# Bidirectional retention with Fourier mixing, adaptive modulation and gated output projection

A Trainium2 kernel in Tile, and a series of changes to it. Each change is traced through the code, then its result is given.

The kernel normalises and modulates the input, projects it chunk by chunk (16 chunks of 128 rows) and parks keys, values, queries, states and gates in DRAM tiles such as `d_st`, `d_q` and `d_rg`. A Fourier branch, built from Strassen-like products and DFT classes, gives `yfs`; the generator `retention` walks the chunks backwards, carrying `state["Sb"]`, and gives `yT`. The query projection `q_all` is a generator resumed by `fill`, so its matmuls fill gaps on the tensor engine; `wo_steps` prepares the output weights through `pull` in the same way. `pair_step` multiplies two chunks at a time with `Wo`, and `o_fin` normalises, gates, adds the residual and stores to `out`. Tile dependencies and slot releases of the pools (`unit` 20, `w2` 16, `w4` 4, `ps` 8) order the engines.

## The inputs

The reference program's inputs, by name, type and shape:

~~~text
x: float32 [1, 2048, 1024]
c: float32 [1, 1024]
ctx: float32 [1, 256, 1024]
c_ctx: float32 [1024]
w_ada: float32 [1, 1024, 3072]
b_ada: float32 [1, 3072]
g_pre: float32 [1, 1024]
g_post: float32 [1, 1024]
w_in: float32 [1, 1024, 3072]
w_fourier: float32 [1, 4, 128, 128]
decay_logit: float32 [1, 2, 4]
ret_gn_gain: float32 [1, 512]
w_out: float32 [1, 1024, 1024]
~~~

## The kernel

This version passes the check below. Parts that the changes do not touch are left out, as marked.

~~~python
import math
from contextlib import ExitStack
import numpy as np
import concourse.bass as bass
import concourse.tile as tile
from concourse import mybir
from concourse._compat import with_exitstack
F32 = mybir.dt.float32
F32R = mybir.dt.float32r
AF = mybir.ActivationFunctionType
ALU = mybir.AluOpType
P = 128
DM = 1024
SEQ = 2048
CTX = 256
KT = DM // P
NH = 4
NCH = SEQ // P
NT = SEQ // 256
EPS = 1e-6
QK_SCALE = float(P) ** -0.5
RH = 1.0 / math.sqrt(2.0)
@with_exitstack
def hymba_kernel(ctx: ExitStack, tc: tile.TileContext, a: dict, out: bass.AP):
    nc = tc.nc
    cst = ctx.enter_context(tc.tile_pool(name="cst", bufs=1))
    units = ctx.enter_context(tc.tile_pool(name="units", bufs=20))
    w4 = ctx.enter_context(tc.tile_pool(name="w4", bufs=4))
    w2 = ctx.enter_context(tc.tile_pool(name="w2", bufs=16))
    w1 = ctx.enter_context(tc.tile_pool(name="w1", bufs=2))
    st2 = ctx.enter_context(tc.tile_pool(name="st2", bufs=3))
    sml = ctx.enter_context(tc.tile_pool(name="sml", bufs=3))
    psp = ctx.enter_context(tc.tile_pool(name="psp", bufs=8, space=bass.MemoryType.PSUM))
    drm = ctx.enter_context(tc.tile_pool(name="drm", bufs=1, space=bass.MemoryType.DRAM))
    def unit(shape, dt, name):
        return units.tile(shape, dt, tag="unit", name=name)
    def wk(shape, name, dt=F32):
        return w2.tile(shape, dt, tag="w2", name=name)
    def ps(name, shape=(P, 512)):
        return psp.tile(list(shape), F32, tag="ps", name=name)
    def lo_of(dst, src, hi):
        nc.vector.tensor_tensor(out=dst, in0=src, in1=hi.bitcast(F32), op=ALU.subtract)
    def tt(dst, x, y, op):
        nc.vector.tensor_tensor(out=dst, in0=x, in1=y, op=op)
    mm = nc.tensor.matmul
    dl = cst.tile([P, 8], F32, name="dl")
    cidx = cst.tile([P, 4], F32, name="cidx")
    vec = cst.tile([P, 46], F32, name="vec")
# ... lines 49 to 51 left out
    ident = cst.tile([P, P], F32, name="ident")
    mhalf = cst.tile([P, 8], F32, name="mhalf")
    nc.vector.memset(mhalf, -0.5)
    eps = cst.tile([P, 1], F32, name="eps")
    nc.vector.memset(eps, EPS)
    def rsqrt(dst, src, n, scale):
        t = sml.tile([P, 8], F32, tag="rs", name="rs")
        nc.gpsimd.tensor_scalar(out=t[:, :n], in0=src, scalar1=scale, scalar2=EPS,
                                op0=ALU.mult, op1=ALU.add)
        nc.gpsimd.tensor_tensor(out=dst, in0=t[:, :n], in1=mhalf[:, :n], op=ALU.pow)
    shift, scal = [], []
    x_tiles = {}
    def x_load_t(t):
        xt = unit([P, KT, 256], F32, f"xtx{t}")
        nc.sync.dma_start(out=xt, in_=a["xT"][t])
        x_tiles[t] = xt
    def x_load_k(t):
        xks = []
        for b in range(2):
            xks.append(w4.tile([P, DM], F32, tag="w4", name="xk"))
# ... lines 72 to 74 left out
    def x_stats(t, xks):
        rstd = sml.tile([P, 2], F32, tag="rstd", name="rstd")
        ssum = sml.tile([P, 2], F32, tag="ssum", name="ssum")
# ... lines 78 to 82 left out
    def x_norm_rows(xt, rstd):
        pr = prs[0] = ps("pr", (P, 256))
        for b in range(2):
            nc.tensor.transpose(pr[:, b * P:(b + 1) * P],
                                rstd[:, b:b + 1].to_broadcast([P, P]), ident)
    def x_norm_mul(xt, rstd):
        pr = prs.pop(0)
        nc.vector.tensor_tensor(out=xt, in0=xt, in1=pr.unsqueeze(1).to_broadcast([P, KT, 256]),
                                op=ALU.mult)
# ... lines 92 to 105 left out
    def w_units(nm):
        return [unit([P, 2, 2, 512], F32R, f"{nm}{u}") for u in range(4)]
# ... lines 108 to 121 left out
    def proj_kt(o, hi, lo, tok, wu, kt, first, last):
        whi, wlo = wu[kt // 2][:, 0, kt % 2, :], wu[kt // 2][:, 1, kt % 2, :]
        mm(o, hi[:, kt, tok], whi, start=first, stop=False)
        mm(o, hi[:, kt, tok], wlo, start=False, stop=False)
        mm(o, lo[:, kt, tok], whi, start=False, stop=last)
    def proj(o, hi, lo, tok, wu):
        for kt in range(KT):
            proj_kt(o, hi, lo, tok, wu, kt, kt == 0, kt == KT - 1)
    def hb(t4):
        return t4.unsqueeze(2).to_broadcast([P, NH, P])
    def cs_load(c):
        cs = w1.tile([P, 3, 64], F32, tag="cs", name="cs")
        nc.sync.dma_start(out=cs, in_=a["rot"][c])
        return cs
    def rotary(src, cs, eng=nc.gpsimd):
        ra = wk([P, NH, P], "ka")
        rb = wk([P, NH, 2, 64], "kb")
        s4 = src.rearrange("p (h a f) -> p h a f", h=NH, a=2)
        tt(ra.rearrange("p h (a f) -> p (h a) f", a=2), src.rearrange("p (h f) -> p h f", f=64),
           cs[:, 0, :].unsqueeze(1).to_broadcast([P, 2 * NH, 64]), ALU.mult)
        tt(rb, s4[:, :, ::-1, :], cs[:, 1:3, :].unsqueeze(1).to_broadcast([P, NH, 2, 64]),
           ALU.mult)
        eng.tensor_tensor(out=ra, in0=ra, in1=rb.rearrange("p h a f -> p h (a f)"), op=ALU.add)
        return ra
    def k_decays(kr):
        kf = wk([P, NH, P], "kf")
        kb = wk([P, NH, P], "kb")
        nc.gpsimd.tensor_tensor(out=kf, in0=kr, in1=hb(KF), op=ALU.mult)
        nc.gpsimd.tensor_tensor(out=kb, in0=kr, in1=hb(KB), op=ALU.mult)
        return kf, kb
    def kv_products(kf, kb, v):
        pf, pb = ps("pkvf"), ps("pkvb")
        for dst, kk in ((pf, kf), (pb, kb)):
            for h in range(NH):
                mm(dst[:, h * P:(h + 1) * P], kk[:, h, :], v[:, h, :], start=True, stop=True)
        return pf, pb
    def scan(dst, prev, add, off):
        for h in range(NH):
            part = add(h) if callable(add) else add[:, h * P:(h + 1) * P]
            nc.vector.scalar_tensor_tensor(
                out=dst[:, h, :], in0=prev[:, h, :], scalar=CD[:, off + h:off + h + 1],
                in1=part, op0=ALU.mult, op1=ALU.add)
# ... lines 164 to 189 left out
    def flat(t):
        return t.rearrange("p h d -> p (h d)")
# ... lines 192 to 194 left out
    lg = cst.tile([P, 8], F32, name="lg")
    dk = cst.tile([P, 24], F32, name="dk")
    KF, KB, CD, QF, QB = (dk[:, i:j] for i, j in ((0, 4), (4, 8), (8, 16), (16, 20), (20, 24)))
    GG = cst.tile([P, DM], F32, name="GG")
    LNQ = math.log(QK_SCALE)
    lnq = cst.tile([P, 1], F32, name="lnq")
    nc.gpsimd.memset(lnq, LNQ)
    xt0 = [unit([P, KT, 256], F32, f"xt0{i}") for i in range(2)]
    def x0_load(i, src):
        for q in range(0, KT, 4):
            nc.sync.dma_start(out=xt0[i][:, q:q + 4], in_=src[:, q:q + 4])
    def x0_sq(i, q, on_dve=False):
# ... lines 207 to 209 left out
        if on_dve:
            tt(o, x, x, ALU.mult)
        else:
            nc.scalar.activation(o, x, AF.Square)
    def x0_add(i, x, y, n=2):
        s_ = sq0[i]
        tt(s_[:, x:x + n], s_[:, x:x + n], s_[:, y:y + n], ALU.add)
    def x0_sum(i, n=1):
        p1 = ps("pss", (P, 2))
        for b in range(2):
            for k in range(n):
                mm(p1[:, b:b + 1], sq0[i][:, k, b * P:(b + 1) * P], ones[:, 0:1], start=(k == 0),
                   stop=(k == n - 1))
        ssum = sml.tile([P, 2], F32, tag="ssum", name="ssum")
        rstd = sml.tile([P, 2], F32, tag="rstd", name="rstd")
        nc.scalar.activation(ssum, p1, AF.Identity, scale=1.0 / DM, bias=eps)
        nc.gpsimd.tensor_tensor(out=rstd, in0=ssum, in1=mhalf[:, :2], op=ALU.pow)
        return rstd
    def x0_rows(rstd):
        pr = ps("pr", (P, 256))
        for b in range(2):
            nc.tensor.transpose(pr[:, b * P:(b + 1) * P],
                                rstd[:, b:b + 1].to_broadcast([P, P]), ident)
        rb.append(pr)
    def x0_copy(i):
        r = wk([P, 256], "prs")
        nc.scalar.copy(r, rb[i])
        rb[i] = r
    sq0 = {}
    ada, raws = {}, {}
    def load_ada(kt):
        ada[kt] = unit([P, 2, KT, P], F32, "ada")
        nc.sync.dma_start(out=ada[kt], in_=a["ada_ss"][kt])
    def load_raw(kt, behind=None):
        raws[kt] = w4.tile([P, 2, 512], F32, tag="w4", name="wraw")
        if behind is not None:
            nc.gpsimd.tensor_copy(raws[kt][:, 0, 0:1], behind)
        nc.sync.dma_start(out=raws[kt], in_=a["w_in"][kt * P:(kt + 1) * P, 1536:2560]
                          .rearrange("p (k n) -> p k n", k=2))
    csil = cst.tile([P, 2, KT], F32, name="csil")
    csil32 = wk([P, KT, 32], "csil32")
    gb = cst.tile([P, KT], F32, name="gb")
    m_all = [sml.tile([P, 2, 2], F32, tag=f"m{kt}", name=f"m{kt}", bufs=1) for kt in range(KT)]
# ... lines 253 to 262 left out
    def ada_cols(kt):
# ... lines 264 to 269 left out
        nc.vector.tensor_scalar(out=m[:, :, 0], in0=pm[:, 0, :],
                                scalar1=b2_col[:, kt, 0:1], scalar2=None, op0=ALU.add)
    def w_hi(kt, js=(0, 1)):
        for j in js:
            wu = (wk_u, wv_u)[j]
            nc.scalar.copy(wu[kt // 2][:, 0, kt % 2, :], raws[kt][:, j, :])
    def w_lo(kt, eng, js=(0, 1)):
        raw = raws[kt]
        for j in js:
            wu = (wk_u, wv_u)[j]
            hi, lo = wu[kt // 2][:, 0, kt % 2, :], wu[kt // 2][:, 1, kt % 2, :]
            eng.tensor_tensor(out=lo, in0=raw[:, j, :], in1=hi.bitcast(F32), op=ALU.subtract)
    def mod_z(i, kt):
        z = xt0[i][:, kt, :]
        nc.vector.scalar_tensor_tensor(out=z, in0=z, scalar=m_all[kt][:, 1 - i, 1:2], in1=rb[i],
                                       op0=ALU.mult, op1=ALU.mult)
    def mod_hi(i, kt):
        z = xt0[i][:, kt, :]
        nc.scalar.activation(hl0[i][0][:, kt, :], z, AF.Identity, bias=m_all[kt][:, 1 - i, 0:1])
    def mod_sh(kt):
        z = xt0[1][:, kt, :]
        nc.scalar.activation(z, z, AF.Identity, bias=m_all[kt][:, 0, 0:1])
    def mod_lo(i, kt):
        z, sh = xt0[i][:, kt, :], m_all[kt][:, 1 - i, 0:1]
        hi, lo = hl0[i][0][:, kt, :].bitcast(F32), hl0[i][1][:, kt, :]
        nc.vector.scalar_tensor_tensor(out=lo, in0=z, scalar=sh, in1=hi, op0=ALU.add,
                                       op1=ALU.subtract)
    def first_mm(i, kt, js=(0, 1)):
        hi, lo = hl0[i]
        for wu, acc in [((wk_u, pk), (wv_u, pv))[j] for j in js]:
            for b in range(2):
                proj_kt(acc[2 * i + b], hi, lo, slice(b * P, (b + 1) * P), wu, kt,
                        kt == 0, kt == KT - 1)
    ENG = mybir.EngineType
# ... lines 304 to 311 left out
    e, z, z2, hp = [sml.tile([P, 8], F32, tag=f"ldec{i}", name=f"ldec{i}", bufs=1)
# ... lines 313 to 343 left out
    def keep_warm(n):
        pd = ps("pd", (P, P))
        for _ in range(n):
            nc.tensor.transpose(pd, ident, ident)
    ENG = mybir.EngineType
    d_h = [drm.tile([P, KT, 256], F32, name=f"d_h{t}") for t in range(NT)]
    d_hl = [drm.tile([P, 2, KT, 256], F32, name=f"d_hl{t}") for t in range(NT)]
    d_wq = drm.tile([4, P, 2, 2, 512], F32, name="d_wq")
    d_q = [drm.tile([P, 512], F32, name=f"d_q{c}") for c in range(NCH)]
    d_t = [{n: drm.tile([2, P, 2, 512], F32, name=f"d_{w}{n}") for n in ns}
           for w, ns in (("f", ("T1", "T2", "T3", "T4")),
                         ("o", ("T1", "T2", "T3", "T4")))]
    d_st = [drm.tile([P, 4, 512], F32, name=f"d_st{c}") for c in range(NCH)]
    d_rg = [drm.tile([P, 512], F32, name=f"d_rg{c}") for c in range(NCH)]
    hls = {}
    def h_store(t, xt):
        nc.sync.dma_start(out=d_h[t], in_=xt)
    def hl_store(t, hl):
        for i in range(2):
            nc.sync.dma_start(out=d_hl[t][:, i], in_=hl[i].bitcast(F32))
# ... lines 364 to 372 left out
    def x_tile(t):
        x_load_t(t)
        x_stats(t, x_load_k(t))
    state = {"Sf": None, "Sb": None}
    def ctx_states():
        Sb = st2.tile([P, NH, P], F32, tag="S", name="Sb")
        kb0 = None
        for b in range(2):
            pf, pb = kv_products(*ckv[b])
            Sn = st2.tile([P, NH, P], F32, tag="S", name="Sf")
            if b == 0:
                nc.scalar.copy(flat(Sn), pf)
                kb0 = wk([P, 512], "kb0")
                nc.scalar.copy(kb0, pb)
            else:
                scan(Sn, state["Sf"], pf, 0)
                kb1 = wk([P, NH, P], "kb1")
                nc.scalar.copy(flat(kb1), pb)
                scan(Sb, kb1, kb0, NH)
            state["Sf"] = Sn
        state["Sb"] = Sb
    def kv_tail1(c, kr, v, kf, kb):
        pt = ps("pkT")
# ... lines 396 to 400 left out
    def kv_tail2(c, kr, v, kf, kb):
        Sf = state["Sf"]
        nc.sync.dma_start(out=d_st[c][:, 2, :], in_=flat(Sf))
        pkv = kv_both(kf, kb)
        Sn = st2.tile([P, NH, P], F32, tag="S", name="Sf")
        scan(Sn, Sf, lambda h: pkv[h // 2][:, h % 2, 0, :], 0)
        state["Sf"] = Sn
        kbs = wk([P, NH, P], "kbs")
        for j in range(2):
# ... lines 410 to 412 left out
    FB = [(0, 8), (4, 12), (2, 10), (6, 14), (1, 9), (5, 13), (3, 11), (7, 15)]
    hraw, hcs = {}, {}
    def h_raw(t):
        hraw[t] = []
        for c in FB[t]:
            n = slice(c % 2 * P, c % 2 * P + P)
            for r in range(2):
                hr = wk([P, 4, P], f"hr{t}")
                nc.sync.dma_start(out=hr, in_=d_h[c // 2][:, 4 * r:4 * r + 4, n])
                hraw[t].append(hr)
    def hl_split(dst, x):
        nc.scalar.copy(dst[:, 0], x)
        lo_of(dst[:, 1], x, dst[:, 0])
    def h_comb(t):
        a11, a12, a21, a22 = hraw.pop(t)
        A = hcs[t] = {}
        s1, s2 = wk([P, 4, P], "hs1"), wk([P, 4, P], "hs2")
        for n in ("A11", "A12", "S2"):
            A[n] = w4.tile([P, 2, 4, P], F32R, tag="w4", name=n)
        for n in ("S1", "S3"):
            u = unit([P, 2, 2, 4, P], F32R, n)
            A[n], A["A22" if n == "S1" else "S4"] = u[:, 0], u[:, 1]
        hl_split(A["A11"], a11)
        hl_split(A["A12"], a12)
# ... lines 437 to 446 left out
    def b_load(src, i):
        raw = w4.tile([P, 2, 512], F32, tag="w4", name="braw")
        nc.sync.dma_start(out=raw, in_=src[i])
        return raw
    def b_split(n, i, raw):
        if i == 0:
            Bw[n] = [unit([P, 2, 2, 512], F32R, f"{n}{j}") for j in range(2)]
        hl_split(Bw[n][i], raw)
    def quarter(w, col, r, g):
        x = a[w][r * 512:r * 512 + 512, col + 512 * g:col + 512 * g + 512]
        return x.rearrange("(i k p) n -> i p k n", k=2, p=P)
    def b_src(n):
        if n[0] == "B":
            return quarter("w_in", 0, int(n[1]) - 1, int(n[2]) - 1)
        return d_t[0][n]
    def b_op(n):
        for i in range(2):
            b_split(n, i, b_load(b_src(n), i))
# ... lines 465 to 484 left out
    def wq_op(u):
        raw = w4.tile([P, 2, 512], F32, tag="w4", name="wraw")
        nc.sync.dma_start(out=raw, in_=a["w_in"][u * 256:(u + 1) * 256, 1024:1536]
                          .rearrange("(k p) n -> p k n", p=P))
        hi = w4.tile([P, 2, 512], F32R, tag="w4", name="wqh")
        nc.scalar.copy(hi, raw)
        nc.sync.dma_start(out=d_wq[u][:, 0], in_=hi.bitcast(F32))
        lo = w4.tile([P, 2, 512], F32R, tag="w4", name="wql")
        lo_of(lo, raw, hi)
        nc.sync.dma_start(out=d_wq[u][:, 1], in_=lo.bitcast(F32))
    def kr_of(p1, c):
        return rotary(p1, cs_load(c))
    d_dec = drm.tile([P, 3, NH, P], F32, name="d_dec")
    def decay_tables():
# ... lines 499 to 501 left out
        for h in range(NH):
            lf, lb = lg[:, h:h + 1], lg[:, NH + h:NH + h + 1]
            for t, i, d, b in zip(tabs_, (0, 2, 3, 1), (lf, lf, lb, lb), (lnq, lnq, lnq, 0.0)):
                nc.scalar.activation(t[:, h, :], idx[:, i, :], AF.Exp, scale=d, bias=b)
        nc.gpsimd.tensor_tensor(out=tabs_[0], in0=tabs_[0], in1=tabs_[3], op=ALU.mult)
        for i in range(3):
            nc.sync.dma_start(out=d_dec[:, i], in_=tabs_[i])
    def v_of(p2, c):
        v = wk([P, NH, P], "v")
        nc.scalar.copy(flat(v), p2)
        nc.sync.dma_start(out=d_st[c][:, 1, :], in_=flat(v))
        return v
    def rg_of(p3, c, q=nc.sync):
        rg = wk([P, 512], "rg")
        nc.scalar.activation(rg, p3, AF.Silu)
        q.dma_start(out=d_rg[c], in_=rg)
    ckv, xk2 = [], []
    pend = []
    def first_tile():
        hi, lo = hl0[1]
        accs(2, pv)
        for b in range(2):
            proj(pv[2 + b], hi, lo, slice(b * P, (b + 1) * P), wv_u)
        for j in range(KT):
            w_split(wr_u, j, wr_raw[j], eng=gp_ if j in (1, 3) else nc.vector,
                    part=(0, 1) if j > 1 else (1,))
            if j in (0, 1, 3, 4):
                b = j // 3
                kv = wk([P, NH, P], "vc" if j in (1, 4) else "kc")
                nc.scalar.copy(flat(kv), (pv if j in (1, 4) else pk)[b])
                if j in (1, 4):
                    ckv[b] = (ckv[b], kv)
                else:
                    ckv.append(kv)
            if j == 1:
# ... lines 537 to 543 left out
        def gate(b, kts):
            for kt in kts:
                proj_kt(p3, hi, lo, slice(b * P, (b + 1) * P), wr_u, kt, kt == 0, kt == KT - 1)
        gate(0, range(KT))
        x_stats(1, xk1)
        x_norm_rows(*x_tiles[1])
        krv = [(rotary(pk[2 + b], css[b]), v_of(pv[2 + b], b)) for b in range(2)]
        x_norm_mul(*x_tiles[1])
        xt = x_tiles.pop(1)[0]
# ... lines 553 to 568 left out
    C, X = slice(1, 2), slice(0, 1)
    def accs(n, acc):
        acc += [ps(f"p0{len(acc)}") for _ in range(n)]
    def prep(i, kt):
        mod_z(i, kt)
        mod_hi(i, kt)
        mod_lo(i, kt)
    def w_prep(kt):
        for j in range(2):
            w_hi(kt, (j,))
            w_lo(kt, nc.vector, (j,))
    with tc.manual_schedule(engines={ENG.PE, ENG.DVE, ENG.Activation, ENG.Pool, ENG.SP}):
# ... lines 581 to 623 left out
        for kt in range(1, KT + 1):
# ... lines 625 to 633 left out
            if kt == 1:
                r1 = x0_sum(1, 2)
                ada_cols(2)
                x0_rows(r1)
                x0_copy(1)
                prep(0, 2)
# ... lines 640 to 665 left out
    def gate_acc(kt):
        wa = w4.tile([P, DM], F32, tag="w4", name="wag")
        nc.sync.dma_start(out=wa, in_=a["ada_g"][kt * P:(kt + 1) * P, :])
        if kt == 0:
            nc.vector.tensor_scalar(out=GG, in0=wa, scalar1=csil[:, 0, kt:kt + 1], scalar2=None,
                                    op0=ALU.mult)
        else:
            nc.vector.scalar_tensor_tensor(out=GG, in0=wa, scalar=csil[:, 0, kt:kt + 1], in1=GG,
                                           op0=ALU.mult, op1=ALU.add)
    gfs = []
    def gate_prep():
        gfs.append(wk([P, P], "ones"))
        nc.vector.memset(gfs[0], 1.0)
        for j in range(2):
            js = slice(j * 512, (j + 1) * 512)
            gfs.append((wk([P, 512], "bg"), wk([P, 512], "gpost")))
            for x, n in zip(gfs[-1], ("b_gate", "g_post")):
                nc.sync.dma_start(out=x, in_=a[n][:, js].to_broadcast([P, 512]))
    def gate_fin():
        ones = gfs[0]
        for j in range(2):
            js = slice(j * 512, (j + 1) * 512)
            bg_, gp = gfs[1 + j]
            pg = ps("pg")
            mm(pg, ones, GG[:, js], start=True, stop=True)
            tt(bg_, pg, bg_, ALU.add)
            tt(GG[:, js], bg_, gp, ALU.mult)
    def k_part(c, hi, lo, tok):
        p1 = ps("pk")
        proj(p1, hi, lo, tok, wk_u)
        return kr_of(p1, c)
    def v_part(c, hi, lo, tok):
        p2 = ps("pv")
        proj(p2, hi, lo, tok, wv_u)
        return v_of(p2, c)
    def rg_part(c, hi, lo, tok):
        p3 = ps("pr")
        proj(p3, hi, lo, tok, wr_u)
        rg_of(p3, c)
# ... lines 705 to 710 left out
    for t in range(1, NT - 1):
        hi, lo = hls.pop(t)
        for b in range(2):
            c = 2 * t + b
            tok = slice(b * P, (b + 1) * P)
            kr = k_part(c, hi, lo, tok)
            kv_tail1(*pend[0])
# ... lines 718 to 720 left out
            if b == 0:
                if t + 2 < NT:
                    x_tile(t + 2)
                x_prep(t + 1)
            if t == 1 and b == 0:
                decay_tables()
            for kt in {(5, 1): (0, 1), (6, 0): (2, 3, 4), (6, 1): (5, 6, 7)}.get((t, b), ()):
# ... lines 728 to 731 left out
    hi, lo = hls.pop(NT - 1)
    toks = [slice(b * P, (b + 1) * P) for b in range(2)]
    b_op("B21")
    b_op("T1")
# ... lines 736 to 756 left out
    R = [unit([P, 4, 512], F32, f"R{i}") for i in range(4)]
    d_sg = drm.tile([4, P, SEQ], F32, name="d_sg")
    def blk(j):
        return R[j // 4][:, j % 4, :]
    def product(o, A, B, first):
        for kt in range(4):
            whi, wlo = B[kt // 2][:, 0, kt % 2, :], B[kt // 2][:, 1, kt % 2, :]
            for i, (x, w) in enumerate(((0, whi), (0, wlo), (1, whi))):
                mm(o, A[:, x, kt, :], w, start=(first and kt + i == 0),
                   stop=(kt + i == 5), skip_group_check=not first)
    def two(dst, x, y, sign):
        nc.vector.scalar_tensor_tensor(out=dst, in0=x, scalar=2.0, in1=y, op0=ALU.mult,
                                       op1=ALU.add if sign > 0 else ALU.subtract)
    def stt(dst, x, sc, y):
        nc.vector.scalar_tensor_tensor(out=dst, in0=x, scalar=sc, in1=y, op0=ALU.mult,
                                       op1=ALU.add)
    def copy_of(src, n):
        d = wk([P, 512], n)
        nc.scalar.copy(d, src)
        return d
# ... lines 777 to 789 left out
    def fg_sum(t, b, x, y):
        fgs[t, b] = wk([P, 512], "fg")
        tt(fgs[t, b], x, y, ALU.add)
    def f_second(j, c21):
        tt(blk(j + 8), blk(j), c21, ALU.subtract)
        tt(blk(j), blk(j), c21, ALU.add)
    def f_tile(t):
        A, j = hcs.pop(t), FB[t][0]
        X = ps("pX")
        product(X, A["A11"], Bw["B11"], True)
        p1 = copy_of(X, "p1")
        if t:
            fg_T(t - 1, 1)
        Y = ps("pY")
        product(Y, A["A12"], Bw["B21"], True)
        tt(blk(j), Y, p1, ALU.add)
        if t:
            fg_T(t - 1, 0)
        product(X, A["S2"], Bw["T2"], False)
        u2 = copy_of(X, "u2")
        Z = ps("pZ")
        if t == NT - 1:
            q_prep()
            W = ps("pW")
# ... lines 814 to 837 left out
    def butterfly(t):
        i = t // 4
        if t % 4 == 1 or t % 4 == 3:
            j = i if t % 4 == 1 else i + 2
            tt(blk(j + 4), blk(j), blk(j + 4), ALU.subtract)
            two(blk(j), blk(j), blk(j + 4), -1)
# ... lines 844 to 851 left out
    def put(u, i, src):
        nc.scalar.copy(u[:, 0, i, :], src)
        lo_of(u[:, 1, i, :], src, u[:, 0, i, :])
    def load_table(k):
        tb = unit([P, 2, 4, 256], F32R, f"tab{k}")
        nc.gpsimd.dma_start(out=tb, in_=a["tabs"][k])
        return tb
    PAIRS = {2: (4, 6, 5, 7, math.pi / 4), 1: (8, 12, 9, 13, math.pi / 8),
             5: (10, 14, 11, 15, 5 * math.pi / 8)}
    ops = {}
    def ops_pair(r):
        p0, q0, p1, q1, an = PAIRS[r]
        c_, s_ = math.cos(an), math.sin(an)
        us = ops[r] = [unit([P, 2, 2, 512], F32R, f"op{r}{i}") for i in range(2)]
        ta, tb = wk([P, 512], "ta"), wk([P, 512], "tb")
        nc.scalar.activation(ta, blk(q1), AF.Copy, scale=-s_)
        stt(ta, blk(p1), c_, ta)
        yield
        nc.scalar.activation(tb, blk(p1), AF.Copy, scale=s_)
        stt(tb, blk(q1), c_, tb)
        yield
        for i, op in enumerate((ALU.add, ALU.subtract)):
            for j, (x0, d) in enumerate(((p0, ta), (q0, tb))):
                t = wk([P, 512], "bt")
                tt(t, blk(x0), d, op)
                put(us[i], j, t)
                yield
    def ops_even():
        ops[0] = []
        for j in (2, 0):
# ... lines 882 to 884 left out
            ops[0].append(u)
            yield
    weo = []
    def load_wf():
        ccs, wfa = wk([P, 2, P], "ccs"), wk([P, 512], "wfa")
        nc.sync.dma_start(out=ccs, in_=a["ccs"])
        nc.sync.dma_start(out=wfa, in_=a["wf"])
        return ccs, wfa
# ... lines 893 to 900 left out
    def cls_T(r, g):
        tb, ops_ = tabs[r], ops[r]
        gs = slice(g * P, (g + 1) * P)
        pt = ps("pT")
        q4 = pt.rearrange("p (a n) -> p a n", a=4)
        def acc(dst, terms):
            for i, (u, ub, t) in enumerate(terms):
                mm(dst, u[:, 0, ub, gs], tb[:, 0, t, :], start=(i == 0), stop=False)
                mm(dst, u[:, 0, ub, gs], tb[:, 1, t, :], start=False, stop=False)
                mm(dst, u[:, 1, ub, gs], tb[:, 0, t, :], start=False, stop=(i == 1))
        if r:
            for i in range(2):
                acc(q4[:, i::2, :], [(ops_[i], 0, 2 * i), (ops_[i], 1, 2 * i + 1)])
        else:
            acc(q4[:, 0::3, :], [(ops_[0], 0, 0), (ops_[0], 1, 1)])
            acc(q4[:, 1:3, :], [(ops_[1], 0, 2), (ops_[1], 1, 3)])
# ... lines 917 to 920 left out
    def cls_y(r, T, g):
        th, tl = T
        pp, pq = ps("pp", (P, 258)), ps("pq", (P, 256))
        n = 256 if r else 258
        for dst, wm, cs in ((pp[:, :n], weo[0][:, 0], slice(0, n)),
                           (pq, weo[0][:, 1], slice(256, 512))):
            mm(dst, wm[:, 0, g, :], th[:, cs], start=True, stop=False)
            mm(dst, wm[:, 0, g, :], tl[:, cs], start=False, stop=False)
            mm(dst, wm[:, 1, g, :], th[:, cs], start=False, stop=True)
        p_sb = wk([P, 258], "p_sb")
        nc.scalar.copy(p_sb[:, :n], pp[:, :n])
        y12 = wk([P, 2, 256], "y12")
        def gate(d, y):
            nc.gpsimd.tensor_tensor(out=d, in0=y, in1=d, op=ALU.mult)
        if r:
            tt(y12[:, 0], p_sb[:, :256], pq, ALU.subtract)
# ... lines 937 to 940 left out
            gate(s4[:, ::-1, ::-1, 8 - r], y4[:, 1])
        else:
            for i, op in enumerate((ALU.subtract, ALU.add)):
                tt(y12[:, i, 0:128], p_sb[:, 0:128], pq[:, 128:256], op)
# ... lines 945 to 955 left out
    def chunk(c):
        return chunks.setdefault(c, Chunk())
    qh, qr = {}, {}
    def q_load(c, own=False):
        if own:
            u = unit([P, 2, KT, P], F32R, "qh")
            qh[c] = [u[:, 0], u[:, 1]]
        else:
            qh[c] = [w4.tile([P, KT, P], F32R, tag="w4", name="qh") for _ in range(2)]
        for i in range(2):
            nc.sync.dma_start(out=qh[c][i].bitcast(F32),
                              in_=d_hl[c // 2][:, i, :, c % 2 * P:c % 2 * P + P])
        qh[c].append(cs_load(c))
    def q_prep():
        for u in range(4):
            wq_u.append(unit([P, 2, 2, 512], F32R, f"wq{u}"))
            nc.sync.dma_start(out=wq_u[u].bitcast(F32), in_=d_wq[u])
        q_load(NCH - 1)
        load_tab(0)
        wfs.extend(load_wf())
        q_load(NCH - 2)
    def q_T(c):
        x = qr.pop(c)
        pt = ps("pqT")
        for h in range(NH):
            nc.tensor.transpose(pt[:, h * P:(h + 1) * P], x[:, h, :], ident)
        qT = wk([P, 512], "qTs")
        nc.scalar.copy(qT, pt)
        nc.scalar.dma_start(out=d_q[c], in_=qT)
    def q_all():
        for c in range(NCH - 1, -1, -1):
            p1 = ps("pq")
            hi, lo, cs = qh.pop(c)
            for kt in range(KT):
                proj_kt(p1, hi, lo, slice(0, P), wq_u, kt, kt == 0, kt == KT - 1)
                if kt == KT - 1:
                    qr[c] = rotary(p1, cs, nc.vector)
                    if c > 1:
                        q_load(c - 2, c == 2)
                if kt == 7 and c + 1 in qr:
                    q_T(c + 1)
                if kt % 2:
                    yield 1
        yield 0
        q_T(0)
    q_gen = q_all()
    def fill(n):
        for _ in range(n):
            next(q_gen, 0)
    def load_sd(c):
        ch = chunk(c)
        ch.sd = unit([P, 4, NH, P], F32, f"sd{c}")
        nc.sync.dma_start(out=ch.sd.rearrange("p s h d -> p s (h d)"), in_=d_st[c])
    def load_q(c):
        ch = chunk(c)
        ch.qT = wk([P, NH, P], "qT")
        nc.sync.dma_start(out=flat(ch.qT), in_=d_q[c])
    def load_rg(c):
        ch = chunk(c)
        ch.rg = wk([P, 512], "rgl")
        nc.sync.dma_start(out=ch.rg, in_=d_rg[c])
    dec = []
    def retention(c):
        ch = chunks[c]
        sd, qT = ch.sd, ch.qT
        qd = [wk([P, NH, P], n) for n in ("qfT", "qbT")]
        for i, dst in enumerate(qd):
            tt(dst, qT, dec[0][:, 1 + i], ALU.mult)
        yield
        psc = ps("psc")
        for h in range(NH):
            mm(psc[:, h * P:(h + 1) * P], sd[:, 0, h, :], qT[:, h, :], start=True, stop=True)
        mk = wk([P, NH, P], "mk")
        tt(mk, psc.rearrange("p (h n) -> p h n", h=NH), dec[0][:, 0], ALU.mult)
        yield
        Sb = state["Sb"]
        po = ps("po")
        on = wk([P, NH, P], "on")
        bs = sml.tile([P, NH, 6], F32, tag="bs", name="bs")
        mv = sml.tile([P, NH, 2], F32, tag="mv", name="mv")
        for h in range(NH):
            o = po[:, h * P:(h + 1) * P]
            mm(o, qd[0][:, h, :], sd[:, 2, h, :], start=True, stop=False)
            mm(o, qd[1][:, h, :], Sb[:, h, :], start=False, stop=False)
            mm(o, mk[:, h, :], sd[:, 1, h, :], start=False, stop=True)
        o3 = po.rearrange("p (h d) -> p h d", h=NH)
        if c > 0:
            Sn = st2.tile([P, NH, P], F32, tag="S", name="Sb")
            scan(Sn, Sb, flat(sd[:, 3]), NH)
            state["Sb"] = Sn
        for h in range(NH):
            nc.vector.bn_stats(out=bs[:, h, :], in_=o3[:, h, :])
        for h in range(NH):
            nc.vector.bn_aggr(out=mv[:, h, :], in_=bs[:, h, :])
        rs = sml.tile([P, NH], F32, tag="grs", name="grs")
        nb = sml.tile([P, NH], F32, tag="gnb", name="gnb")
# ... lines 1052 to 1054 left out
        for h in range(NH):
            nc.scalar.activation(on[:, h, :], o3[:, h, :], AF.Identity,
                                 bias=nb[:, h:h + 1], scale=rs[:, h:h + 1])
        nc.gpsimd.tensor_tensor(out=on, in0=on,
                                in1=ch.rg.rearrange("p (h d) -> p h d", h=NH), op=ALU.mult)
        yield
        pt = ps("pyT")
        for h in range(NH):
            nc.tensor.transpose(pt[:, h * P:(h + 1) * P], on[:, h, :], ident)
        ch.yT = pt.rearrange("p (h n) -> p h n", h=NH)
        yield
    oA, yfs = {}, {}
    def load_yf(p):
        yfs[p] = w4.tile([P, 2, 4, P], F32, tag="w4", name="yf")
        for i in range(2):
            nc.sync.dma_start(out=yfs[p][:, i], in_=d_yf[2 * p + 1 - i])
    def o_first(p):
        A = oA[p] = {}
        y = yfs[p]
        A["A11"] = w4.tile([P, 2, 4, P], F32R, tag="w4", name="A11")
        hl_split(A["A11"], y[:, 0])
        u = unit([P, 2, 2, 4, P], F32R, "oS3")
        A["S3"], A["S4"] = u[:, 0], u[:, 1]
        s3 = wk([P, 4, P], "os3")
        tt(s3, y[:, 0], y[:, 1], ALU.subtract)
        hl_split(A["S3"], s3)
    def o_a(p):
        A, y, r = oA[p], yfs[p], chunks.pop(2 * p + 1).yT
        A["A12"] = w4.tile([P, 2, 4, P], F32R, tag="w4", name="A12")
        hl_split(A["A12"], r)
        A["s4"] = wk([P, 4, P], "os4")
        tt(A["s4"], r, y[:, 0], ALU.add)
    def o_b(p):
        A, y, r = oA[p], yfs.pop(p), chunks.pop(2 * p).yT
        u = unit([P, 2, 2, 4, P], F32R, "oS1")
        A["S1"], A["A22"] = u[:, 0], u[:, 1]
        A["S2"] = w4.tile([P, 2, 4, P], F32R, tag="w4", name="S2")
        tt(y[:, 1], r, y[:, 1], ALU.add)
        tt(y[:, 0], y[:, 1], y[:, 0], ALU.subtract)
        hl_split(A["S2"], y[:, 0])
        hl_split(A["S1"], y[:, 1])
        hl_split(A["A22"], r)
        s4 = A.pop("s4")
        tt(s4, s4, y[:, 1], ALU.subtract)
        hl_split(A["S4"], s4)
    junk = []
    def o_sq(ss, j, x):
        nc.scalar.activation(junk[0], x, AF.Square, scale=1.0 / 32.0, accum_out=ss[:, j:j + 1])
    def o_fin(c, ss, xs):
        s1 = sml.tile([P, 1], F32, tag="s1", name="s1")
        r1 = sml.tile([P, 1], F32, tag="r1", name="r1")
        nc.gpsimd.tensor_scalar(out=s1, in0=ss[:, 1:2], scalar1=ss[:, 0:1], scalar2=EPS,
                                op0=ALU.add, op1=ALU.add)
        nc.gpsimd.tensor_tensor(out=r1, in0=s1, in1=mhalf[:, :1], op=ALU.pow)
        if c == 0:
            xo, t = ([wk([P, 512], n) for _ in range(2)] for n in ("xo", "t"))
            for j in range(2):
                js = slice(j * 512, (j + 1) * 512)
                nc.sync.dma_start(out=xo[j], in_=a["x"][0:P, js])
                tt(t[j], xs[j], GG[:, js], ALU.mult)
            for j in range(2):
                nc.vector.scalar_tensor_tensor(out=xo[j], in0=t[j], scalar=r1, in1=xo[j],
                                               op0=ALU.mult, op1=ALU.add)
                nc.sync.dma_start(out=out[0:P, j * 512:(j + 1) * 512], in_=xo[j])
            return
        for j in range(2):
            js = slice(j * 512, (j + 1) * 512)
            xo = wk([P, 512], "xo")
            nc.sync.dma_start(out=xo, in_=a["x"][c * P:(c + 1) * P, js])
            t = wk([P, 512], "t")
            nc.vector.scalar_tensor_tensor(out=t, in0=xs[j], scalar=r1, in1=GG[:, js],
                                           op0=ALU.mult, op1=ALU.mult)
            nc.gpsimd.tensor_tensor(out=xo, in0=xo, in1=t, op=ALU.add)
            nc.sync.dma_start(out=out[c * P:(c + 1) * P, js], in_=xo)
    tabs = {}
    order_f = [2, 1, 5, 0]
    d_yf = drm.tile([NCH, P, 4, P], F32, name="d_yf")
    def spill(g):
        nc.sync.dma_start(out=d_yf[:, :, g, :].rearrange("c p n -> p c n"),
                          in_=sg[g].rearrange("p (c n) -> p c n", c=NCH))
    rets = {}
    bg = []
    def pull(n):
        while n > 0 and bg:
            if next(bg[0], 0) == 0:
                bg.pop(0)
            else:
                n -= 1
    def gen1(g):
        for _ in g:
            yield 1
    def load_tab(k):
        tabs[order_f[k]] = load_table(k)
    wq_u, wfs, last, sg, Wo = [], [], {}, [], {}
    def wo_steps():
        seq = [(n, kt) for n in ("B11", "B21", "T2", "T1", "T3", "B22", "T4") for kt in range(4)]
        raws = {}
        def load(n, kt):
            raws[n, kt] = wk([P, 512], "wor")
            src = quarter("w_out", 0, int(n[1]) - 1, int(n[2]) - 1) if n[0] == "B" else d_t[1][n]
            nc.sync.dma_start(out=raws[n, kt],
                              in_=src[kt // 2, :, kt % 2])
        for x in seq[:3]:
            load(*x)
        yield 1
        for i, (n, kt) in enumerate(seq):
            if kt == 0:
                Wo[n] = []
            if kt % 2 == 0:
                Wo[n].append(unit([P, 2, 2, 512], F32R, f"o{n}{kt}"))
            if i + 3 < len(seq):
                load(*seq[i + 3])
            w_split(Wo[n], kt, raws.pop((n, kt)), gains[4 + kt] if n in ("B21", "B22") else None)
            yield 1
    def fg_tiles():
        for g in range(4):
            sg.append(unit([P, SEQ], F32, f"sg{g}"))
            for c in FB[NT - 1]:
                s_ = slice((c - 7) * P, c * P)
                nc.sync.dma_start(out=sg[g][:, s_], in_=d_sg[g][:, s_])
    with tc.manual_schedule(engines={ENG.PE}):
        for t in range(NT):
            f_tile(t)
    N1 = NCH - 1
    HP = NT - 1
    with tc.manual_schedule(engines={ENG.PE, ENG.DVE, ENG.Activation, ENG.Pool, ENG.SP}):
        X, Z, A = last["X"], last["Z"], last["A"]
# ... lines 1182 to 1187 left out
        pull(2)
        fill(4)
        fg_tiles()
        fg_T(NT - 1, 1)
        fg_T(NT - 1, 0)
        pull(9)
        fill(2)
        fold_wf(*wfs)
        fill(2)
        load_tab(1)
        def T(k, g):
            return cls_T(order_f[k], g)
        def Y(k, g, t):
            cls_y(order_f[k], t, g)
        pend = []
        for k in range(4):
# ... lines 1204 to 1212 left out
            if k == 3:
                load_sd(N1)
                load_q(N1)
                load_rg(N1)
                dec.append(unit([P, 3, NH, P], F32, "dec"))
                nc.sync.dma_start(out=dec[0], in_=d_dec)
                load_sd(N1 - 1)
                load_q(N1 - 1)
                load_rg(N1 - 1)
            for g in range(4):
                pend.append((k, g, T(k, g)))
                fill(2)
                if len(pend) > 1:
                    Y(*pend.pop(0))
                if k == 3 and g > 1:
                    spill(g - 2)
                pull(2)
        rets[N1] = retention(N1)
        rets[N1 - 1] = retention(N1 - 1)
        ra, rb_ = rets.pop(N1), rets.pop(N1 - 1)
        fill(2)
        Y(*pend.pop(0))
        next(ra)
        fill(2)
        next(ra)
        next(rb_)
        pull(1)
        fill(2)
        spill(2)
        next(rb_)
        next(ra)
        fill(2)
        next(rb_)
        pull(2)
        fill(2)
        next(ra)
        spill(3)
        pull(2)
        fill(2)
        next(rb_)
        pull(2)
        fill(4)
        yfs[HP] = w4.tile([P, 2, 4, P], F32, tag="w4", name="yf")
        for g in range(4):
            nc.scalar.copy(yfs[HP][:, ::-1, g, :], sg[g][:, (N1 - 1) * P:].rearrange(
                "p (b n) -> p b n", b=2))
        o_first(HP)
        pull(2)
        for c in (N1 - 2, N1 - 3):
            load_sd(c)
            load_q(c)
        fill(4)
        o_a(HP)
        o_b(HP)
        pull(2)
        junk.append(wk([P, 512], "junk"))
        for c in (N1 - 2, N1 - 3):
            load_rg(c)
        load_yf(HP - 1)
        pull(99)
    def pair_step(p):
        A = oA.pop(p)
        ca, cb = 2 * p - 1, 2 * p - 2
        ra = retention(ca) if p else iter(())
        rb_ = retention(cb) if p else iter(())
        def go(r):
            next(r, 0)
        ss = [sml.tile([P, 2], F32, tag=f"oss{i}", name="oss") for i in range(2)]
        go(ra)
        X = ps("pX")
        product(X, A["A11"], Wo["B11"], True)
        p1 = copy_of(X, "p1")
        if p == HP:
            fill(2)
        go(ra)
        go(rb_)
        Y = ps("pY")
        product(Y, A["A12"], Wo["B21"], True)
        tt(p1, Y, p1, ALU.add)
        o_sq(ss[0], 0, p1)
        if p == HP:
            fill(2)
        go(ra)
        go(rb_)
        if p:
            o_first(p - 1)
        if p > 1:
            load_sd(ca - 2)
            load_q(ca - 2)
            load_rg(ca - 2)
        product(X, A["S2"], Wo["T2"], False)
        u2 = copy_of(X, "u2")
        if p == HP:
            fill(2)
        go(rb_)
        if p > 1:
            load_sd(cb - 2)
            load_q(cb - 2)
            load_rg(cb - 2)
        Z = ps("pZ")
        product(Z, A["S1"], Wo["T1"], True)
        p5 = copy_of(Z, "p5")
        go(ra)
        if p:
            o_a(p - 1)
        product(X, A["S3"], Wo["T3"], False)
        tt(p5, X, p5, ALU.add)
        o_sq(ss[1], 1, p5)
        product(Z, A["S4"], Wo["B22"], False)
        tt(u2, Z, u2, ALU.add)
        o_sq(ss[0], 1, u2)
        go(rb_)
        if p:
            o_b(p - 1)
        if p > 1:
            load_yf(p - 2)
        o_fin(2 * p + 1, ss[0], (p1, u2))
        product(X, A["A22"], Wo["T4"], False)
        o_sq(ss[1], 0, X)
        o_fin(2 * p, ss[1], (X, p5))
    with tc.manual_schedule(engines={ENG.PE}):
        for p in range(HP, -1, -1):
            pair_step(p)
def _tables():
# ... lines 1337 to 1356 left out
    def ang(nn, ll):
        return 2 * np.pi * ((nn[:, None] * ll[None, :]) % SEQ) / SEQ
# ... lines 1359 to 1375 left out
def _layouts(i):
# ... lines 1377 to 1382 left out
    def col(v):
        return v.reshape(-1, P).T
    b2 = i["b_ada"][0][:2 * DM].reshape(2, KT, P).transpose(2, 1, 0).reshape(P, 2 * KT)
    d["vec"] = np.concatenate([b2, col(i["g_pre"][0]), col(i["c"][0]), col(i["c_ctx"]),
                               col(i["ret_gn_gain"][0]), np.tile(np.eye(32, 2, dtype=np.float32), (4, 1))], 1)
# ... lines 1388 to 1402 left out
def _build(arrays):
    import concourse.bacc as bacc
    nc = bacc.Bacc("TRN2", target_bir_lowering=False, num_devices=1, dynamic_dma_scratch_size=1024)
    aps = {k: nc.dram_tensor("in_" + k, v.shape, mybir.dt.from_np(v.dtype), kind="ExternalInput").ap()
           for k, v in arrays.items()}
    out = nc.dram_tensor("out_0", (SEQ, DM), F32, kind="ExternalOutput").ap()
# ... lines 1409 to 1411 left out
def kernel(**inputs):
    from concourse.bass_utils import run_bass_kernel_spmd
    arrays = {**_layouts({k: np.asarray(v) for k, v in inputs.items()}), **_tables()}
    nc = _build(arrays)
    r = run_bass_kernel_spmd(nc, [{"in_" + k: v for k, v in arrays.items()}], core_ids=[0])
    return r.results[0]["out_0"].reshape(1, SEQ, DM)
~~~

## The check

Each version is built for the chip and then run in the instruction-level simulator with its race detector on. The run must end, and the outputs must be finite and agree with the reference within bounds. A version can fail by a data race (a PSUM bank conflict among them), a semaphore race, a deadlock, NaN or inf, wrong values, a read of memory that it has not written, or a refusal by the build. The simulator fills memory that was never written with NaN and refuses most reads of bytes that still belong to an earlier tile. Tile gives a tile its slot at its first write; tiles of one tag take their slots in the order in which the code first writes them, while other ready work may be reordered; a deadlock over slots is found when the kernel is built.

## Change 1, to the kernel above

~~~diff
--- before.py
+++ after.py
@@ -989,14 +989,13 @@
             for kt in range(KT):
                 proj_kt(p1, hi, lo, slice(0, P), wq_u, kt, kt == 0, kt == KT - 1)
                 if kt == KT - 1:
-                    qr[c] = rotary(p1, cs, nc.vector)
+                    qr[c] = rotary(p1, cs)
                     if c > 1:
-                        q_load(c - 2, c == 2)
-                if kt == 7 and c + 1 in qr:
+                        q_load(c - 2)
+                if kt == 3 and c + 1 in qr:
                     q_T(c + 1)
                 if kt % 2:
                     yield 1
-        yield 0
         q_T(0)
     q_gen = q_all()
     def fill(n):
@@ -1022,13 +1021,13 @@
         for i, dst in enumerate(qd):
             tt(dst, qT, dec[0][:, 1 + i], ALU.mult)
         yield
+        Sb = state["Sb"]
         psc = ps("psc")
         for h in range(NH):
             mm(psc[:, h * P:(h + 1) * P], sd[:, 0, h, :], qT[:, h, :], start=True, stop=True)
         mk = wk([P, NH, P], "mk")
         tt(mk, psc.rearrange("p (h n) -> p h n", h=NH), dec[0][:, 0], ALU.mult)
         yield
-        Sb = state["Sb"]
         po = ps("po")
         on = wk([P, NH, P], "on")
         bs = sml.tile([P, NH, 6], F32, tag="bs", name="bs")
@@ -1258,15 +1257,15 @@
                 "p (b n) -> p b n", b=2))
         o_first(HP)
         pull(2)
-        for c in (N1 - 2, N1 - 3):
-            load_sd(c)
-            load_q(c)
         fill(4)
         o_a(HP)
         o_b(HP)
         pull(2)
+        fill(4)
         junk.append(wk([P, 512], "junk"))
         for c in (N1 - 2, N1 - 3):
+            load_sd(c)
+            load_q(c)
             load_rg(c)
         load_yf(HP - 1)
         pull(99)
@@ -1282,18 +1281,16 @@
         X = ps("pX")
         product(X, A["A11"], Wo["B11"], True)
         p1 = copy_of(X, "p1")
-        if p == HP:
-            fill(2)
         go(ra)
         go(rb_)
         Y = ps("pY")
         product(Y, A["A12"], Wo["B21"], True)
         tt(p1, Y, p1, ALU.add)
         o_sq(ss[0], 0, p1)
+        go(ra)
+        go(rb_)
         if p == HP:
             fill(2)
-        go(ra)
-        go(rb_)
         if p:
             o_first(p - 1)
         if p > 1:
@@ -1302,8 +1299,6 @@
             load_rg(ca - 2)
         product(X, A["S2"], Wo["T2"], False)
         u2 = copy_of(X, "u2")
-        if p == HP:
-            fill(2)
         go(rb_)
         if p > 1:
             load_sd(cb - 2)
~~~

The change gives q_all's rotary the default GpSimd engine, makes its loads plain q_load(c - 2), transposes at kt == 3, drops yield 0, reads state["Sb"] a step earlier in retention, and moves fills and loads. Two things are to be checked: whether the Sb that retention(N1 - 1) captures is the one retention(N1) produces, and whether q_T has written d_q[c] before each load_q(c).

In `retention` the third step runs `scan(Sn, Sb, flat(sd[:, 3]), NH)` and then `state["Sb"] = Sn`, while `Sb = state["Sb"]` now stands in the second step, above `psc`. The first pair is driven as `next(ra)` twice, `next(rb_)` twice, then `next(ra)`, then `next(rb_)`. Chunk 14 therefore takes `Sb` in its second step, before chunk 15's third step has replaced it. It multiplies `qd[1]` with the state that chunk 15 also used, scans from that state, and puts its own `Sn` into `state["Sb"]` in place of chunk 15's. Rows 1792 to 1919 lack chunk 15's `sd[:, 3]`, and every lower chunk inherits a state without it. In `pair_step` the third `go(ra)` precedes the second `go(rb_)`, so the order breaks only in this first pair.

With `kt == 3`, `q_T(c)` falls in resume 66 - 4c of `q_all` for c from 15 to 1, and `q_T(0)` in resume 65. The printed `fill` calls give 32 resumes before `load_q(N1)`, 64 before `load_q(N1 - 2)` and 66 within the first `pair_step`. Every `d_q[c]` precedes its load; the outputs are finite but wrong.

Verdict: it gives wrong values.

Result: the version gave wrong values.

~~~text
output 0 (1, 2048, 1024): relative error 8.839e-02 (under 2e-2 is asked for); farthest at (0, 1917, 437): -5.9680399894714355 for 7.427596092224121
~~~

## Change 2, to the kernel above

~~~diff
--- before.py
+++ after.py
@@ -1258,15 +1258,15 @@
                 "p (b n) -> p b n", b=2))
         o_first(HP)
         pull(2)
-        for c in (N1 - 2, N1 - 3):
-            load_sd(c)
-            load_q(c)
         fill(4)
         o_a(HP)
         o_b(HP)
         pull(2)
+        fill(4)
         junk.append(wk([P, 512], "junk"))
         for c in (N1 - 2, N1 - 3):
+            load_sd(c)
+            load_q(c)
             load_rg(c)
         load_yf(HP - 1)
         pull(99)
@@ -1282,18 +1282,16 @@
         X = ps("pX")
         product(X, A["A11"], Wo["B11"], True)
         p1 = copy_of(X, "p1")
-        if p == HP:
-            fill(2)
         go(ra)
         go(rb_)
         Y = ps("pY")
         product(Y, A["A12"], Wo["B21"], True)
         tt(p1, Y, p1, ALU.add)
         o_sq(ss[0], 0, p1)
+        go(ra)
+        go(rb_)
         if p == HP:
             fill(2)
-        go(ra)
-        go(rb_)
         if p:
             o_first(p - 1)
         if p > 1:
@@ -1302,8 +1300,6 @@
             load_rg(ca - 2)
         product(X, A["S2"], Wo["T2"], False)
         u2 = copy_of(X, "u2")
-        if p == HP:
-            fill(2)
         go(rb_)
         if p > 1:
             load_sd(cb - 2)
~~~

The change moves the load_sd and load_q calls for N1 - 2 and N1 - 3 behind o_b(HP), adds a fill(4) there, and leaves one fill(2) in the first pair_step. Two things are to be checked: whether the fill calls carry q_all through q_T(0) before load_q(0) reads d_q[0], and whether the sd and qT tiles get slots in the new order of first writes without a circular wait.

`q_all` yields four times for each of 16 chunks, meets `yield 0` in resume 65 and runs `q_T(0)` in resume 66. The printed `fill` calls give 8 resumes around `fold_wf`, 32 in the loops over `k` and `g`, then six times 2 and one 4: 56. The `fill(4)` before `o_a(HP)` and the one behind `o_b(HP)` make 64, and `fill(2)` in `pair_step` makes 66. `load_q(0)` is `load_q(cb - 2)` at p = 2, so `d_q[0]` is stored first and the tracked dependency holds the load back.

Resumes 61 to 64 hold the last reads of the four `wq_u` tiles and of chunk 0's `qh`, all of tag `unit`. Their matmuls need those tiles and a `ps` bank, of which the two `yT` tiles hold two of eight, and no `unit` tile first written after resume 56, so they never wait for `oS1` or `sd`. Behind them `pair_step` still reads 14 `Wo` tiles, `dec`, `oS3`, `oS1` and two `sd`: 19 of 20 slots. In `w2`, `qr[0]`, two `qT`, two `rgl` and four `wor` tiles make 9 of 16. Once the `wor` tiles are split, the four `qd`, two `mk`, `p1`, `on` and `junk` that `pair_step` writes ahead of `q_T(0)` bring the other five to 14. No circle closes.

Verdict: it passes the check.

Result: the version passed the check.

## Change 3, on top of change 2

~~~diff
--- before.py
+++ after.py
@@ -1258,15 +1258,15 @@
                 "p (b n) -> p b n", b=2))
         o_first(HP)
         pull(2)
+        for c in (N1 - 2, N1 - 3):
+            load_sd(c)
+            load_q(c)
         fill(4)
         o_a(HP)
         o_b(HP)
         pull(2)
-        fill(4)
         junk.append(wk([P, 512], "junk"))
         for c in (N1 - 2, N1 - 3):
-            load_sd(c)
-            load_q(c)
             load_rg(c)
         load_yf(HP - 1)
         pull(99)
@@ -1282,16 +1282,18 @@
         X = ps("pX")
         product(X, A["A11"], Wo["B11"], True)
         p1 = copy_of(X, "p1")
+        if p == HP:
+            fill(2)
         go(ra)
         go(rb_)
         Y = ps("pY")
         product(Y, A["A12"], Wo["B21"], True)
         tt(p1, Y, p1, ALU.add)
         o_sq(ss[0], 0, p1)
+        if p == HP:
+            fill(3)
         go(ra)
         go(rb_)
-        if p == HP:
-            fill(2)
         if p:
             o_first(p - 1)
         if p > 1:
~~~

The change moves load_sd and load_q back ahead of o_a(HP), removes the added fill(4), and places a fill(2) and a fill(3) in the first pair_step. Two things are to be checked: whether the sd tiles can take unit slots ahead of oS1 without a circular wait, and whether the remaining fill calls resume q_all often enough for q_T(0) to write d_q[0] before load_q(0).

Leaving the `Wo` tiles aside, the first writes of tag `unit` now run `oS3`, two `sd`, `oS1`. With four `wq_u`, chunk 0's `qh` and `dec` that is 10 tiles, which leaves room for ten of the 14 `Wo` tiles in the 20 slots; `B22`'s first tile is first written ahead of the two `sd`, so `oS1`, `B22`'s second tile and the two `T4` tiles wait for `wq_u`. Its last reads are resumes 61 to 64, inside `pair_step`. Ahead of them the tensor engine runs `product` with `Wo["B11"]` and `Wo["B21"]` and chunk 13's `psc`, which need none of `oS1`, `B22` and `T4`. The slots come free and no circle closes.

`q_all` yields 1 in 64 resumes (16 chunks of 4), reaches `yield 0` in resume 65, and only resume 66 runs `q_T(0)`. The printed `fill` calls give 8 + 32 + 12 + 4 + 4 = 60 resumes before `o_a(HP)`, and none follow until `pair_step` adds 2 and 3. The total is 65: the generator stops at `yield 0`, and the store `nc.scalar.dma_start(out=d_q[c], in_=qT)` is never issued for c = 0. At p = 2, `load_q(cb - 2)` is `load_q(0)` and reads `d_q[0]`, which nothing wrote and which the simulator holds as NaN.

Verdict: it produces NaN or inf.

Result: the version produced NaN or inf.

~~~text
NonfiniteError: d_q0_155 has 65536 nan elements, 100%
~~~
